# A change to a kernel

A Trainium2 kernel in raw Bass. Each change is traced through the code before it is run; then its result is given, and at the end why.

## The inputs

From the reference program:

~~~python
D_MODEL = 2048
BATCH = 1
SEQ = 256
DEPTH = 2
N_DIFF_HEADS = 4
DIFF_HEAD_DIM = 128
DIFF_V_DIM = 2 * DIFF_HEAD_DIM
N_DIFF_MAPS = 2 * N_DIFF_HEADS
Q_BLOCK = 128
N_RET_HEADS = 4
RET_KEY_DIM = 256
RET_V_DIM = 256
RET_CHUNK = 128
ROPE_BASE = 10000.0
NUM_BUCKETS = 32
MAX_DISTANCE = 128
POOL_WINDOWS = (2, 4, 8, 16)
N_POOL_GROUPS = 4
POOL_GROUP_DIM = D_MODEL // N_POOL_GROUPS
D_FF = 5632
CONV_WIDTH = 3
EPS = 1e-6
NEG_INF = -1e30
DIFF_QK_WIDTH = N_DIFF_HEADS * 2 * DIFF_HEAD_DIM
DIFF_V_WIDTH = N_DIFF_HEADS * DIFF_V_DIM
RET_QK_WIDTH = N_RET_HEADS * RET_KEY_DIM
RET_V_WIDTH = N_RET_HEADS * RET_V_DIM
IN_SPLITS = (DIFF_QK_WIDTH, DIFF_QK_WIDTH, DIFF_V_WIDTH,
             RET_QK_WIDTH, RET_QK_WIDTH, RET_V_WIDTH, RET_V_WIDTH)
IN_WIDTH = sum(IN_SPLITS)
MIX_WIDTH = DIFF_V_WIDTH + RET_V_WIDTH
N_PAR_LAYERS = (DEPTH + 1) // 2
N_POOL_LAYERS = DEPTH // 2
kernel_name = "hybrid_diffattn_retention_pool_convffn"
_drawn_inputs = setup_inputs
def setup_inputs(seed: int = 0) -> dict:
    key = jax.random.key(seed)
    ks = jax.random.split(key, 20)
    f32 = jnp.float32
    nrm = lambda k, shape, s: jax.random.normal(k, shape, f32) * s
    return {
        "x": nrm(ks[0], (BATCH, SEQ, D_MODEL), 1.0),
        "rel_bias": nrm(ks[1], (NUM_BUCKETS, N_DIFF_MAPS), 0.5),
        "mix_norm": 1.0 + nrm(ks[2], (DEPTH, D_MODEL), 0.02),
        "ffn_norm": 1.0 + nrm(ks[3], (DEPTH, D_MODEL), 0.02),
        "final_norm": 1.0 + nrm(ks[4], (D_MODEL,), 0.02),
        "w_in": nrm(ks[5], (N_PAR_LAYERS, D_MODEL, IN_WIDTH), D_MODEL ** -0.5),
        "w_out": nrm(ks[6], (N_PAR_LAYERS, MIX_WIDTH, D_MODEL), MIX_WIDTH ** -0.5),
        "lam_q1": nrm(ks[7], (N_PAR_LAYERS, DIFF_HEAD_DIM), 0.1),
        "lam_k1": nrm(ks[8], (N_PAR_LAYERS, DIFF_HEAD_DIM), 0.1),
        "lam_q2": nrm(ks[9], (N_PAR_LAYERS, DIFF_HEAD_DIM), 0.1),
        "lam_k2": nrm(ks[10], (N_PAR_LAYERS, DIFF_HEAD_DIM), 0.1),
        "diff_subln": 1.0 + nrm(ks[11], (N_PAR_LAYERS, DIFF_V_DIM), 0.02),
        "pool_w": nrm(ks[12], (N_POOL_LAYERS, N_POOL_GROUPS, POOL_GROUP_DIM, POOL_GROUP_DIM), POOL_GROUP_DIM ** -0.5),
        "pool_scale": 1.0 + nrm(ks[13], (N_POOL_LAYERS, D_MODEL), 0.02),
        "w_up": nrm(ks[14], (DEPTH, D_MODEL, 2 * D_FF), D_MODEL ** -0.5),
        "conv_w": nrm(ks[15], (DEPTH, CONV_WIDTH, 2 * D_FF), CONV_WIDTH ** -0.5),
        "conv_b": nrm(ks[16], (DEPTH, 2 * D_FF), 0.01),
        "w_down": nrm(ks[17], (DEPTH, D_FF, D_MODEL), D_FF ** -0.5),
    }
def setup_inputs(seed=0):
    import zlib
    import numpy as np
    out = dict(_drawn_inputs(seed))
    spreads = {}
    factors = {'ffn_norm': 3.319,
     'final_norm': 2.865,
     'lam_k1': 3.146,
     'lam_q2': 3.07,
     'diff_subln': 5.341,
     'pool_scale': 4.934,
     'conv_b': 6.905}
    for name, (base, spread) in spreads.items():
        noise = np.random.default_rng([zlib.crc32(name.encode()), seed]).standard_normal(out[name].shape)
        drawn = base * np.exp(spread * noise) if base else spread * noise
        out[name] = __import__('jax').numpy.asarray(drawn.astype(out[name].dtype))
    for name, factor in factors.items():
        out[name] = (out[name] * factor).astype(out[name].dtype)
    return out
~~~

## The kernel

This version passes the check below. Parts that the changes do not touch are left out, as marked.

~~~python
import math
from contextlib import ExitStack
import concourse.bass as bass
from concourse import mybir
ALU = mybir.AluOpType
ACT = mybir.ActivationFunctionType
AX = mybir.AxisListType
F32 = mybir.dt.float32
F32R = mybir.dt.float32r
P = 128
EPS = 1e-6
LAM_INIT = 0.8 - 0.6 * math.exp(-0.3 * 0)
POOL_WINDOWS = (2, 4, 8, 16)
RAW_SLOTS = 4
KT = 4
def trunk_kernel(nc, xT, rel_bias, norm_g, w_in, w_out, lam, subln, pool_w, pool_scale,
                 w_up, conv, w_down, bucket_onehot, rot_cos, rot_sin, decay, pool_matrix, ident_in, flip_in, outT):
    D, S = xT.shape
    DT = D // P
    DEPTH = w_up.shape[0]
    FF = w_down.shape[1]
    FT = FF // P
    COLS = KT * P
    PAIRS = FF // COLS
    DN_UNITS = FF // COLS
    DN_GROUPS = D // COLS
    UP_UNITS = D // COLS
    BD = rel_bias.shape[1]
# ... lines 29 to 37 left out
    ACCS = [(G, 2 * half, 4 * G + 2 * half, 2) for G, (_, kind) in enumerate(GROUPS) if kind == "f" for half in range(2)]
    ACCS += [(G, 0, 4 * G, 4) for G, (_, kind) in enumerate(GROUPS) if kind != "f"]
    ACCS.sort()
    ACC_AT = {a[2]: i for i, a in enumerate(ACCS)}
# ... lines 42 to 46 left out
    U_UP = [U_OUT + 16, 0]
    U_DN = [U_UP[0] + 8 * PAIRS, 0]
    U_POOL = U_DN[0] + DN_UNITS * DN_GROUPS
    U_UP[1] = U_POOL + 4
    U_DN[1] = U_UP[1] + 8 * PAIRS
    G_OUT = ACC_OUT[-1]
    G_UP = [G_OUT + 4, 0]
    G_DN = [G_UP[0] + 2 * PAIRS, 0]
    G_POOL = G_DN[0] + DN_GROUPS
    G_UP[1] = G_POOL + 4
    G_DN[1] = G_UP[1] + 2 * PAIRS
# ... lines 58 to 68 left out
    SQ_ADDS = [5, 5, 7, 5, 4]
    SQ_BASE = [sum(SQ_ADDS[:n]) for n in range(6)]
# ... lines 71 to 75 left out
    TURN = 32
    NEAR = [P + w for w in POOL_WINDOWS]
    ctx = ExitStack()
    with ctx:
        mixer = ExitStack()
        def sb(name, shape, dt=F32, stack=ctx):
            return stack.enter_context(nc.sbuf_tensor(name, shape, dt))
# ... lines 83 to 85 left out
        hi = sb("hi", [P, KT, COLS], F32R)
        lo = sb("lo", [P, KT, COLS], F32R)
        sqacc = sb("sqacc", [P, 4, S])
        sqt = sb("sqt", [P, 4, S])
        rstd = sb("rstd", [P, S + 2])
        rms = sb("rms", [P, S + 2])
        gains = sb("gains", [P, 5, DT])
# ... lines 93 to 95 left out
        ones = sb("ones", [P, P])
        eps = sb("eps", [P, 1])
        spare = sb("spare", [P, 1])
        ident = sb("ident", [P, P])
        with mixer:
# ... lines 101 to 103 left out
            bias = sb("bias", [P, BD, S], stack=mixer)
# ... lines 105 to 127 left out
        gate = bias
        CONSTS = [(relb[0:NB, :], rel_bias), (onehot[:, :], bucket_onehot), (lamv[:, :], lam),
                  (ident[:, :], ident_in), (flip[:, :], flip_in), (sub[:, :], subln)]
# ... lines 131 to 136 left out
        yv = sb("yv", [P, 4, S])
        yg = sb("yg", [P, 4, S])
        z_of = [t.rearrange("p (t k) s -> p t (k s)", t=2) for t in (yv, yg, u, yv)]
        ps = ctx.enter_context(nc.psum_tensor("ps", [P, 8, 512], F32))
        def sem(name):
            return ctx.enter_context(nc.semaphore(name))
# ... lines 143 to 147 left out
        table_in = sem("table_in")
        raw_full = [sem(f"raw_full{i}") for i in range(RAW_SLOTS)]
        hi_done = sem("hi_done")
        lo_done = sem("lo_done")
        w_used = sem("w_used")
        evacuated = sem("evacuated")
        h_hi = sem("h_hi")
# ... lines 155 to 162 stand in the diff
        setup = sem("setup")
        strip_mm = sem("strip_mm")
        strip_sb = sem("strip_sb")
        strip_out = sem("strip_out")
        bias_in = sem("bias_in")
        sqo_folded = sem("sqo_folded")
        lam_prod = sem("lam_prod")
# ... lines 170 to 197 left out
        x_half = sem("x_half")
# ... lines 199 to 209 left out
        quad_in = [sem(f"quad_in{i}") for i in range(4)]
        y0 = sem("y0")
        y1 = sem("y1")
        y2 = sem("y2")
        silu_done = sem("silu_done")
        gated = sem("gated")
        act_hi = sem("act_hi")
# ... lines 217 to 232 stand in the diff
        turned_v = yv[:, :, :].rearrange("p q e -> p (q e)")
# ... lines 234 to 239 stand in the diff
        def acc_banks(i):
            return ps[:, 2 * (i % 2):2 * (i % 2) + 2, :]
        def by_block(view):
            return view.rearrange("p t (b s) -> p t b s", b=2)
        def mirrored(view):
            return by_block(view)[:, :, :, ::-1]
        def acc_out(i):
            G, t, _, _ = ACCS[i]
            return gate[:, 4 * (G - 12) + t:4 * (G - 12) + t + 2, :]
        def wide_bank(G):
            return 4 - 4 * (G % 2)
# ... lines 251 to 256 left out
        def _(sp):
            def unit(view, k0, cols, u, slot, first):
                if first is not None:
                    sp.wait_ge(lo_done, first)
                sp.dma_start(raw[:, slot], view[:, k0:k0 + KT, cols]).then_inc(raw_full[slot], 16)
            def tiles(w):
                return w.rearrange("(k p) f -> p k f", p=P)
            def free_at(u, j):
                return KT * (u + (min(j - 2, 0) if j < RAW_SLOTS else j - 3))
            def move_quads(n):
                for k, G in enumerate(QUAD_GROUPS):
                    if n == 4 * G + 8:
                        sp.wait_ge(rows_turned, k + 1)
                        for b in range(4):
                            for q in range(4):
                                sp.dma_start(quads_u[q * TURN:(q + 1) * TURN, b * S:(b + 1) * S],
                                             turned_u[b * TURN:(b + 1) * TURN, q * S:(q + 1) * S]).then_inc(quad_there[b], 16)
            win = tiles(w_in[0])
            for n in range(U_OUT):
                c, kind = GROUPS[n // 4]
                move_quads(n)
                if kind == "f":
                    c += HALF * (n % 4 // 2)
                    sp.wait_ge(lo_done, KT * (n - 3))
# ... lines 281 to 283 left out
                if n == 9:
                    for dst, src in TABLES:
                        sp.dma_start(dst, src).then_inc(table_in, 16)
                if n < 2:
                    for kt in range(KT):
                        t = 4 * n + kt
                        if t:
                            sp.dma_start(x[:, t], tiles(xT)[:, t]).then_inc(x_piece(n, kt), 16)
                        sp.dma_start(raw[:, n, kt], win[:, t, c:c + COLS]).then_inc(w_piece(n, kt), 16)
                        if not t:
                            sp.dma_start(x[:, t], tiles(xT)[:, t]).then_inc(x_piece(n, kt), 16)
                    continue
                if n < 4:
                    sp.dma_start(x[:, 4 * n:4 * n + 4], tiles(xT)[:, 4 * n:4 * n + 4]).then_inc(x_in[n], 16)
                unit(win, 4 * (n % 4), slice(c, c + COLS), n, n % 4, KT * (n - 3) if n >= 4 else None)
                if n == 4:
                    for dst, src in CONSTS:
                        sp.dma_start(dst, src).then_inc(c_in, 16)
            wout = tiles(w_out[0])
            for n in range(16):
                g = n // 4
                if n in (8, 12):
                    sp.wait_ge(m_turned, n // 4 - 1)
                    for b in range(4):
                        for q in range(4):
                            sp.dma_start(quads_m[q * TURN:(q + 1) * TURN, b * S:(b + 1) * S],
                                         turned_m[b * TURN:(b + 1) * TURN, q * S:(q + 1) * S]).then_inc(m_in[b], 16)
                move_quads(U_OUT + n)
                unit(wout, 4 * (n % 4), slice(g * COLS, (g + 1) * COLS), U_OUT + n, n % 4, KT * (U_OUT + n - 3))
            for l in range(DEPTH):
                if l == 1:
                    for g in range(4):
                        unit(tiles(pool_w[0, g]), 0, slice(0, COLS), U_POOL + g, g, free_at(U_POOL, g))
                wup, wdn = tiles(w_up[l]), tiles(w_down[l])
                def up_units(i):
                    for gt in range(2):
                        for j in range(UP_UNITS):
                            n = U_UP[l] + 4 * gt + j
                            unit(wup, KT * j, bass.ds(i * COLS + gt * FF, COLS), n, j, i * (8 * KT) + KT * (n - 3))
                up_units(0)
                sp.wait_ge(evacuated, G_UP[l] + 1)
                for b in range(4):
                    for q in range(4):
                        sp.dma_start(quads_v[q * TURN:(q + 1) * TURN, b * S:(b + 1) * S],
# ... lines 328 to 347 stand in the diff
                for kt in range(KT):
                    pe.wait_ge(lo_done, base + KT * n + kt + 1)
                    if ready is not None:
                        ready(kt)
                    mv = moving(kt)
                    def wide(m):
                        pe.matmul(ps[:, bank + m, :], hi[:, kt, m * P:(m + 1) * P], mv, start=first and kt == 0,
                                  stop=False, skip_group_check=True)
                    def narrow(m):
                        return pe.matmul(ps[:, bank + m, S:2 * S], lo[:, kt, m * P:(m + 1) * P], mv[:, 0:S],
                                         start=False, stop=last and kt == KT - 1, skip_group_check=True)
                    if in_rows is None or kt in in_rows:
                        for row in (0, 2):
                            wide(row)
                            wide(row + 1)
                            narrow(row)
                            mm = narrow(row + 1)
                    else:
                        for m in range(4):
                            wide(m)
                            mm = narrow(m)
# ... lines 369 to 425 stand in the diff
                    for a in range(2):
                        mv = h[:, 8 * j + 2 * kt + a, :]
                        for m in range(2):
                            c = slice(a * HALF + m * P, a * HALF + (m + 1) * P)
                            pe.matmul(acc[:, m, :], hi[:, kt, c], mv, start=first and kt == 0 and a == 0, stop=False,
                                      skip_group_check=True)
                        for m in range(2):
                            c = slice(a * HALF + m * P, a * HALF + (m + 1) * P)
                            mm = pe.matmul(acc[:, m, S:2 * S], lo[:, kt, c], mv[:, 0:S], start=False,
                                           stop=last and kt == KT - 1 and a == 1, skip_group_check=True)
                    mm.then_inc(w_used, 1)
            def narrow_unit(n, acc, first, last):
                for kt in range(KT):
                    t = KT * n + kt
                    xh, xl = h[:, t, 0:S], h[:, t, S:2 * S]
                    pe.wait_ge(lo_done, t + 1)
                    pe.wait_ge(h_hi, t + 1)
                    for m in range(4):
                        c, out = slice(m * P, (m + 1) * P), acc[:, m // 2, (m % 2) * S:(m % 2 + 1) * S]
                        pe.matmul(out, hi[:, kt, c], xh, start=first and kt == 0 and m % 2 == 0, stop=False,
                                  skip_group_check=True)
                        pe.matmul(out, lo[:, kt, c], xh, start=False, stop=False, skip_group_check=True)
                    pe.wait_ge(h_lo, t + 1)
                    for m in range(4):
                        c, out = slice(m * P, (m + 1) * P), acc[:, m // 2, (m % 2) * S:(m % 2 + 1) * S]
                        mm = pe.matmul(out, hi[:, kt, c], xl, start=False, stop=last and kt == KT - 1,
                                       skip_group_check=True)
                    mm.then_inc(w_used, 1)
            def token_unit(n, acc, first, last, j, ready=None, src=h, base=0):
                for kt in range(KT):
                    pe.wait_ge(lo_done, base + KT * n + kt + 1)
                    if ready is not None:
                        ready(kt)
                    for t in range(2):
                        xh = src[:, KT * j + kt, t * P:(t + 1) * P]
                        xl = src[:, KT * j + kt, S + t * P:S + (t + 1) * P]
                        pe.matmul(acc[:, t, :], xh, hi[:, kt, :], start=first and kt == 0, stop=False,
                                  skip_group_check=True)
                        pe.matmul(acc[:, t, :], xh, lo[:, kt, :], start=False, stop=False, skip_group_check=True)
                        mm = pe.matmul(acc[:, t, :], xl, hi[:, kt, :], start=False, stop=last and kt == KT - 1,
                                       skip_group_check=True)
                    mm.then_inc(w_used, 1)
            def sum_squares(n, bank):
                pe.wait_ge(sq_added, SQ_BASE[n + 1])
                if n != 2:
                    mm = pe.matmul(ps[:, bank, 0:S], ones[:, :], sqacc[:, 0, :], start=True, stop=True,
                                   skip_group_check=True)
                if n in (0, 2):
                    for t in range(2):
                        mm = pe.matmul(ps[:, bank, S + t:S + t + 1], sqacc[:, 0, t * P:(t + 1) * P], ones[:, 0:1],
                                       start=n == 2 and t == 0, stop=True, skip_group_check=True)
                mm.then_inc(norm_sum, 1)
            def scores(a):
# ... lines 479 to 486 left out
                for m in range(2):
                    t = 2 * (a % 2) + m
                    pe.matmul(ps[:, 4 + m, 0:S], q[:, t, P:2 * P], k[:, t, :], start=True, stop=True,
                              skip_group_check=True)
                    mm = pe.matmul(ps[:, 4 + m, S:S + P], q[:, t, 0:P], k[:, t, 0:P], start=False, stop=True,
                                   skip_group_check=True)
                mm.then_inc(score_mm, 1)
            def turn(a):
# ... lines 495 to 497 left out
                for c in range(3):
                    mm = pe.matmul(ps[:, 6, c * P:(c + 1) * P], am[:, c * P:(c + 1) * P], flip[:, :], start=c == 0,
                                   stop=True, skip_group_check=True)
                mm.then_inc(turned, 1)
            def attend(a):
# ... lines 503 to 507 left out
                for t in range(2):
                    c = slice((a % 2) * HEAD_V + t * P, (a % 2) * HEAD_V + (t + 1) * P)
                    o = ps[:, 7, t * S:(t + 1) * S]
                    pe.matmul(o[:, 0:P], v[:, 0, c], amT[:, 2 * P:3 * P], start=t == 0, stop=True,
                              skip_group_check=True)
                    pe.matmul(o[:, P:2 * P], v[:, 0, c], amT[:, 0:P], start=False, stop=False, skip_group_check=True)
                    mm = pe.matmul(o[:, P:2 * P], v[:, 1, c], amT[:, P:2 * P], start=False, stop=True,
                                   skip_group_check=True)
                mm.then_inc(head_mm, 1)
            def head_squares(n):
# ... lines 518 to 522 left out
                pe.matmul(ps[:, 6, 0:S], ones[:, :], sqo[:, 0, :], start=True, stop=True,
                          skip_group_check=True).then_inc(ssq_mm, 1)
            def ret_scores(r):
# ... lines 526 to 531 left out
                for t in range(2):
                    i = 2 * (r % 2) + t
                    pe.matmul(ps[:, 4, 0:S], k[:, i, 0:P], q[:, i, :], start=t == 0, stop=t == 1,
                              skip_group_check=True)
                    mm = pe.matmul(ps[:, 4, S:S + P], k[:, i, P:2 * P], q[:, i, P:2 * P], start=False, stop=t == 1,
                                   skip_group_check=True)
                mm.then_inc(rscore_mm, 1)
            def retain(r):
# ... lines 540 to 543 left out
                for t in range(2):
# ... lines 545 to 547 left out
                    mm = pe.matmul(o[:, P:2 * P], v[:, 1, c], sc[:, 0, S:S + P], start=False, stop=True,
                                   skip_group_check=True)
# ... lines 550 to 556 left out
            for n in range(U_OUT):
                G, j = divmod(n, 4)
# ... lines 559 to 589 left out
            for g in range(4):
                G = G_OUT + g
                pe.wait_ge(evacuated, G - 1)
# ... lines 593 to 604 left out
            for l in range(DEPTH):
                if l == 1:
                    def pool_tokens(g):
# ... lines 608 to 611 left out
                        for m in range(4):
                            c = slice(m * P, (m + 1) * P)
                            out = ps[:, b + m // 2, (m % 2) * S:(m % 2 + 1) * S]
                            pe.matmul(out[:, 0:NEAR[g]], z[:, 0, c], pool_m[:, g, 0:NEAR[g]], start=m % 2 == 0, stop=False,
                                      skip_group_check=True)
                            mm = pe.matmul(out[:, P:2 * P], z[:, 1, c], pool_m[:, g, S:S + P], start=False, stop=True,
                                           skip_group_check=True)
                        mm.then_inc(pooled_mm, 1)
# ... lines 620 to 634 left out
                def up(i, first):
                    for gt in range(2):
                        G = G_UP[l] + gt
                        pe.wait_ge(evacuated, i * 2 + G - (2 if first and gt == 0 and l == 1 else 1))
                        for j in range(UP_UNITS):
                            def split(kt):
                                pe.wait_ge(h_lo, H_BASE[2 * l + 1] + KT * j + kt + 1)
                            token_unit(U_UP[l] + 4 * gt + j, ps[:, wide_bank(G):wide_bank(G) + 2, :], j == 0,
# ... lines 643 to 645 left out
                            if first and gt == 1 and j == 0:
                                sum_squares(2 * l + 1, wide_bank(G_UP[l]) + 3)
                up(0, True)
                pe.wait_ge(rms_done, 2 * l + 2)
                with pe.Fori(1, PAIRS) as i:
                    up(i, False)
                for g in range(DN_GROUPS):
                    G = G_DN[l] + g
                    pe.wait_ge(evacuated, G - 1)
# ... lines 655 to 667 stand in the diff
            def w_hi(n, base, slot, uses, between=None):
                sc_e.wait_ge(raw_full[slot], uses)
                for kt in range(KT):
                    if n:
                        sc_e.wait_ge(w_used, base + KT * (n - 1) + kt + 1)
                    a_.activation(hi[:, kt, :], raw[:, slot, kt, :], ACT.Copy).then_inc(hi_done, 1)
                    if between is not None:
                        between(kt)
            def h_one(g, m, gain):
                t = g * 4 + m
                a_.activation(h[:, t, 0:S], x[:, t, :], ACT.Copy, scale=gains[:, gain, t:t + 1]).then_inc(h_hi, 1)
# ... lines 679 to 693 left out
            def square(n, g):
                if g >= 2:
                    sc_e.wait_ge(sq_added, SQ_BASE[n] + g - 1)
# ... lines 697 to 699 left out
                a_.activation(dst[:, :, :], x[:, 4 * g:4 * g + 4, :], ACT.Square).then_inc(sq_ready, 1)
            def root(n, bank):
                sc_e.wait_ge(norm_sum, n + 1)
                w = NORM_COLS[n]
                a_.activation(rms[:, w], ps[:, bank, w], ACT.Sqrt, scale=1.0 / D, bias=eps[:, :]).then_inc(rms_done, 1)
            def exps(a):
                sc_e.wait_ge(negmaxed, a + 1)
                for b, cols in enumerate((slice(0, S), slice(S, S + P))):
                    for m in range(2):
                        i = 2 * b + m
                        a_.activation(sc[:, m, cols], sc[:, m, cols], ACT.Exp, bias=negmx[:, i:i + 1],
                                      accum_out=den[:, i:i + 1]).then_inc(exped, 1)
            def keep_turned(a):
# ... lines 713 to 715 left out
                a_.activation(amT[:, :], ps[:, 6, 0:384], ACT.Copy).then_inc(turned_sb, 1)
            def keep_head(n):
# ... lines 718 to 721 left out
                a_.activation(heads[:, 2 * i:2 * i + 2, :], ps[:, 7, :].rearrange("p (t s) -> p t s", t=2),
                              ACT.Copy).then_inc(head_kept, 1)
                if n:
                    sc_e.wait_ge(ssq_mm, n)
                a_.activation(sqo[:, :, :], ps[:, 7, :].rearrange("p (t s) -> p t s", t=2),
                              ACT.Square).then_inc(head_kept, 1)
            def head_root(lo_h, hi_h):
                sc_e.wait_ge(ssq_kept, hi_h)
                c = slice(lo_h % 4, lo_h % 4 + hi_h - lo_h)
                a_.activation(ssq[:, c, :], ssq[:, c, :], ACT.Sqrt, scale=1.0 / HEAD_V, bias=eps[:, :]).then_inc(head_rms, 1)
# ... lines 732 to 866 left out
            for l in range(DEPTH):
                if l == 1:
                    def project_out(g, ts=range(2)):
# ... lines 870 to 872 left out
                        for t in ts:
                            a_.activation(z_of[g][:, t, :], ps[:, POOL_BANKS[g] + t, :], ACT.Copy,
                                          scale=rstd[:, S + t:S + t + 1]).then_inc(z_ready, 1)
# ... lines 876 to 953 left out
                for j in range(DN_UNITS):
# ... lines 955 to 959 left out
                    w_hi(U_DN[l] + j, 0, j % 4, 16 * (R_DN[l][j % 4] + j // 4 + 1), spread)
                    if j == 0:
                        rows_away(G_DN[l] - 1)
# ... lines 963 to 966 left out
                def weigh(kt, g):
                    t = 4 * g - 4 + kt
                    sc_e.wait_ge(sq_ready, 4 * 4 + g)
                    a_.activation(x[:, t, :], x[:, t, :], ACT.Copy, scale=gains[:, 4, t:t + 1]).then_inc(weighted, 1)
                for g in range(1, DN_GROUPS):
                    for j in range(DN_UNITS):
# ... lines 973 to 976 left out
                        if j == 7 and l == 0 and g == 3:
                            a_.activation(spare[:, :], eps[:, :], ACT.Sqrt)
                        if j == 6 and l == 1:
                            between = lambda kt: weigh(kt, g)
                        w_hi(U_DN[l] + j, g * (DN_UNITS * KT), s, (g * DN_USES[s] + (R_DN[l][s] + j // 4 + 1)) * 16,
                             between)
                        if j == 5:
# ... lines 984 to 1009 stand in the diff
                for kt in kts:
                    ve.wait_ge(hi_done, base + KT * n + kt + 1)
                    ve.tensor_tensor(lo[:, kt, :], raw[:, slot, kt, :], hi[:, kt, :].bitcast(F32),
                                     ALU.subtract).then_inc(lo_done, 1)
                    if between is not None:
                        between(kt)
            def add_squares(n, g):
                ve.wait_ge(sq_ready, 4 * n + g + 1)
                if g > 1:
                    ve.wait_ge(sq_added, SQ_BASE[n] + g - 1)
                ve.tensor_tensor(sqacc[:, :, :], sqacc[:, :, :], sqt[:, :, :], ALU.add).then_inc(sq_added, 1)
            def fold_squares(n):
                ve.wait_ge(sq_added, SQ_BASE[n] + SQ_GROUPS[n] - 1)
                ve.tensor_tensor(sqacc[:, 0:2, :], sqacc[:, 0:2, :], sqacc[:, 2:4, :], ALU.add).then_inc(sq_added, 1)
                ve.wait_ge(sq_added, SQ_BASE[n] + SQ_GROUPS[n])
                ve.tensor_tensor(sqacc[:, 0, :], sqacc[:, 0, :], sqacc[:, 1, :], ALU.add).then_inc(sq_added, 1)
            def fold_last(step):
                if step == 0:
                    ve.wait_ge(sq_ready, 4 * 3)
                    ve.tensor_tensor(sqt[:, 0:2, :], sqt[:, 0:2, :], sqt[:, 2:4, :], ALU.add).then_inc(sq_added, 1)
                if step == 1:
                    ve.wait_ge(sq_added, SQ_BASE[3] - 2)
                    ve.tensor_tensor(sqt[:, 0, :], sqt[:, 0, :], sqt[:, 1, :], ALU.add).then_inc(sq_added, 1)
                if step == 2:
                    ve.wait_ge(sq_added, SQ_BASE[3] - 1)
                    ve.tensor_tensor(sqacc[:, 0, :], sqacc[:, 0, :], sqt[:, 0, :], ALU.add).then_inc(sq_added, 1)
            def h_lo_group(n, g, gain, ms=range(4)):
                for m in ms:
                    t = 4 * g + m
                    ve.wait_ge(h_hi, H_BASE[n] + t + 1)
                    ve.scalar_tensor_tensor(h[:, t, S:2 * S], x[:, t, :], gains[:, gain, t:t + 1],
                                            h[:, t, 0:S].bitcast(F32), ALU.mult, ALU.subtract).then_inc(h_lo, 1)
# ... lines 1042 to 1052 left out
            def take_out(i):
                G, t, n, units = ACCS[i]
                acc = acc_banks(i)
                kind = GROUPS[G][1]
                if kind == "t":
                    ve.wait_ge(w_used, KT * (n + units))
# ... lines 1059 to 1067 left out
                ve.tensor_tensor(dst, dst, acc[:, :, S:2 * S], ALU.add).then_inc(half_sum, 1)
                ve.wait_ge(half_sum, halves)
                ve.tensor_tensor(dst, dst, rstd_2, ALU.mult).then_inc(evacuated, 1)
            def turn_rows(G):
                ve.wait_ge(w_used, KT * (4 * G + 4))
                rows = acc_banks(ACC_AT[4 * G]).rearrange("p t (m q f) -> p q (t m) f", m=4, q=4)
# ... lines 1074 to 1368 left out
            def add_down(l, g):
                ve.wait_ge(w_used, KT * (U_DN[l] + DN_UNITS * (g + 1)))
                b, xs = wide_bank(G_DN[l] + g), x[:, 4 * g:4 * g + 4, :]
# ... lines 1372 to 1374 left out
            for l in range(DEPTH):
                if l == 1:
                    def pool_out(g):
                        ve.wait_ge(pooled_mm, g + 1)
                        b = POOL_BANKS[g]
                        for m in range(4):
                            t = 4 * g + m
                            last = ve.scalar_tensor_tensor(x[:, t, :], ps[:, b + m // 2, (m % 2) * S:(m % 2 + 1) * S],
# ... lines 1383 to 1452 left out
                for j in range(DN_UNITS):
                    w_lo(U_DN[l] + j, 0, j % 4)
                    if j == 0:
                        turn_up(KT * U_DN[l], G_DN[l] - 1)
# ... lines 1457 to 1469 left out
                for g in range(1, DN_GROUPS):
                    for j in range(DN_UNITS):
                        between = None
                        if 1 <= j <= 4:
                            between = lambda kt: turn_down(l, g - 1, 4 * (j - 1) + kt)
                        if j == 7 and l == 0:
                            between = lambda kt: h_lo_group(2, g - 1, 2, [kt])
                        w_lo(U_DN[l] + DN_UNITS * g + j, 0, j % 4, between=between)
                        if j == 4:
                            add_turned(l, g - 1)
                        if j == 8 and g > 1:
# ... lines 1481 to 1508 stand in the diff
            rot_n = [0]
            def rotate(buf, i):
                t1, t2 = buf[:, 2 * i, :], buf[:, 2 * i + 1, :]
                def mark(ins):
                    ins.then_inc(rotA, 1)
                    rot_n[0] += 1
                if rot_n[0]:
                    pool_e.wait_ge(rotated, rot_n[0])
                g_.tensor_tensor(rot[:, 0, :], t1, cos[:, :], ALU.mult)
                g_.tensor_tensor(rot[:, 1, :], t2, sin[:, :], ALU.mult)
                g_.tensor_tensor(rot[:, 2, :], t1, sin[:, :], ALU.mult)
                mark(g_.tensor_tensor(t2, t2, cos[:, :], ALU.mult))
                pool_e.wait_ge(rotA, rot_n[0])
                g_.tensor_tensor(t1, rot[:, 0, :], rot[:, 1, :], ALU.subtract)
                g_.tensor_tensor(t2, rot[:, 2, :], t2, ALU.add).then_inc(rotated, 1)
            pool_e.wait_ge(table_in, 16 * N_TABLE)
            for part in range(2):
                pool_e.wait_ge(evacuated, 10 + 5 * part + 2)
                rotate(qb[part], 0)
                rotate(qb[part], 1)
# ... lines 1529 to 1540 stand in the diff
    dist = 255 - np.arange(span)
    d = np.maximum(dist, 0)
    large = 16 + (np.log(np.maximum(d, 1).astype(np.float32) / np.float32(16)) / np.float32(math.log(max_dist / 16))
                  * np.float32(nb - 16)).astype(np.int32)
    bucket = np.where(d < 16, d, np.minimum(large, nb - 1))
    onehot = np.zeros((nb + 1, span), np.float32)
    onehot[bucket[dist >= 0], np.nonzero(dist >= 0)[0]] = 1.0
    onehot[nb, dist < 0] = -1e30
# ... lines 1549 to 1556 left out
    return {
# ... lines 1558 to 1562 left out
        "ident": np.eye(128, dtype=np.float32),
# ... lines 1564 to 1570 left out
    S = a["x"].shape[1]
# ... lines 1572 to 1607 left out
~~~

## The check

Each version is built for the chip and then run in the instruction-level simulator with its race detector on. The run must end, and the outputs must be finite and agree with the reference within bounds. A version can fail by a data race, a semaphore race, a deadlock, NaN or inf, wrong values, a read of memory that it has not written, or a refusal by the build. The simulator fills memory that was never written with NaN and refuses most reads of bytes that still belong to an earlier tile.

## Change 1, to the kernel above

~~~diff
--- before.py
+++ after.py
@@ -155,8 +155,6 @@
         h_lo = sem("h_lo")
         sq_ready = sem("sq_ready")
         sq_added = sem("sq_added")
-        sq_folded = sem("sq_folded")
-        early_added = sem("early_added")
         norm_sum = sem("norm_sum")
         rms_done = sem("rms_done")
         rstd_ready = sem("rstd_ready")
@@ -217,16 +215,23 @@
         act_lo = sem("act_lo")
         z_ready = sem("z_ready")
         pooled_mm = sem("pooled_mm")
-        last_added = sem("last_added")
         weighted = sem("weighted")
-        out_pool = sem("out_pool")
+        x_rows = sem("x_rows")
+        x_there = [sem(f"x_there{i}") for i in range(4)]
         tail_mm = sem("tail_mm")
-        mean_mm = sem("mean_mm")
+        base_mm = sem("base_mm")
+        base_ready = sem("base_ready")
+        rows_added = sem("rows_added")
+        rows_squared = sem("rows_squared")
         token_rms = sem("token_rms")
         token_rstd = sem("token_rstd")
         rstd_mm = sem("rstd_mm")
         rstd_copied = sem("rstd_copied")
+        scaler = sem("scaler")
+        columns_mm = sem("columns_mm")
+        columns_out = sem("columns_out")
         out_ready = sem("out_ready")
+        out_pool = sem("out_pool")
         out_done = sem("out_done")
         turned_u = sqt[:, :, :].rearrange("p q e -> p (q e)")
         quads_u = sqacc[:, :, :].rearrange("p q e -> p (q e)")
@@ -234,6 +239,10 @@
         quads_v = yg[:, :, :].rearrange("p q e -> p (q e)")
         turned_m = qb[0][:, :, :].rearrange("p q e -> p (q e)")
         quads_m = qb[1][:, :, :].rearrange("p q e -> p (q e)")
+        x_turned_rows = yv[:, :, :].rearrange("p q e -> p (q e)")
+        x_tok = x[:, 12:16, :].rearrange("p q e -> p (q e)")
+        y_tok = u[:, :, :].rearrange("p (t k) s -> p t (k s)", t=2)
+        token = [slice(t * P, (t + 1) * P) for t in range(2)]
         rstd_b = rstd[:, 0:S]
         rstd_2 = rstd_b.unsqueeze(1).to_broadcast([P, 2, S])
         rstd_4 = rstd_b.unsqueeze(1).to_broadcast([P, 4, S])
@@ -328,20 +337,41 @@
                                      turned_v[b * TURN:(b + 1) * TURN, q * S:(q + 1) * S]).then_inc(v_there[b], 16)
                 with sp.Fori(1, PAIRS) as i:
                     up_units(i)
-                with sp.Fori(0, DN_GROUPS) as g:
+                def down_unit(g, j):
+                    unit(wdn, KT * j, bass.ds(g * COLS, COLS), U_DN[l], j % 4,
+                         g * (DN_UNITS * KT) + free_at(U_DN[l], j))
+                if l == 1:
+                    for g in range(2):
+                        for j in range(DN_UNITS):
+                            down_unit(g, j)
+                            if g == 1 and j == 4:
+                                sp.wait_ge(x_rows, 1)
+                                for b in range(4):
+                                    for q in range(4):
+                                        sp.dma_start(x_tok[b * TURN:(b + 1) * TURN, q * S:(q + 1) * S],
+                                                     x_turned_rows[q * TURN:(q + 1) * TURN, b * S:(b + 1) * S]
+                                                     ).then_inc(x_there[b], 16)
+                with sp.Fori(2 * l, DN_GROUPS) as g:
                     for j in range(DN_UNITS):
-                        unit(wdn, KT * j, bass.ds(g * COLS, COLS), U_DN[l], j % 4,
-                             g * (DN_UNITS * KT) + free_at(U_DN[l], j))
+                        down_unit(g, j)
             out_k = outT.rearrange("(k p) s -> p k s", p=P)
-            sp.wait_ge(out_ready, 1)
-            sp.dma_start(out_k[:, 4:6], x[:, 4:6]).then_inc(out_done, 16)
-            sp.wait_ge(out_ready, 3)
-            sp.dma_start(out_k[:, 8:12], x[:, 8:12]).then_inc(out_done, 16)
-            sp.wait_ge(out_pool, 1)
-            sp.dma_start(out_k[:, 0:4], x[:, 0:4]).then_inc(out_done, 16)
-            sp.wait_ge(out_ready, 5)
-            sp.dma_start(out_k[:, 14:16], x[:, 14:16]).then_inc(out_done, 16)
-            sp.wait_ge(out_done, 16 * 6)
+            def rows_out_of(t, g):
+                src = yg[:, :, token[t]] if g == 3 else x[:, 4 * g:4 * g + 4, token[t]]
+                sp.dma_start(out_k[:, 4 * g:4 * g + 4, token[t]], src).then_inc(out_done, 16)
+            for t in range(2):
+                sp.wait_ge(out_ready, 2 * t + 1)
+                rows_out_of(t, 0)
+                if t:
+                    sp.wait_ge(columns_out, 8)
+                    rows_out_of(1, 3)
+                sp.wait_ge(out_ready, 2 * t + 2)
+                rows_out_of(t, 1)
+                sp.wait_ge(out_pool, t + 1)
+                rows_out_of(t, 2)
+                if not t:
+                    sp.wait_ge(columns_out, 4)
+                    rows_out_of(0, 3)
+            sp.wait_ge(out_done, 16 * 8)
         @block.tensor
         def _(pe):
             def wide_unit(n, base, bank, first, last, moving, ready=None, in_rows=None):
@@ -369,57 +399,33 @@
                     mm.then_inc(w_used, 1)
             def opening(j):
                 return (0, 3) if j == 0 else ()
-            def last_unit(n, bank, spare_bank):
-                def moving(kt):
-                    return act[:, KT * (DN_UNITS - 1) + kt, :]
-                def wide(kt, m):
-                    pe.matmul(ps[:, bank + m, :], hi[:, kt, m * P:(m + 1) * P], moving(kt), start=False, stop=False,
-                              skip_group_check=True)
-                def narrow(kt, m, stop):
-                    return pe.matmul(ps[:, bank + m, S:2 * S], lo[:, kt, m * P:(m + 1) * P], moving(kt)[:, 0:S],
-                                     start=False, stop=stop, skip_group_check=True)
-                def folded(kt):
-                    out, c = ps[:, spare_bank, 0:S], slice(3 * P, 4 * P)
-                    pe.matmul(out, hi[:, kt, c], moving(kt)[:, 0:S], start=kt == 0, stop=False, skip_group_check=True)
-                    pe.matmul(out, hi[:, kt, c], moving(kt)[:, S:2 * S], start=False, stop=False, skip_group_check=True)
-                    return pe.matmul(out, lo[:, kt, c], moving(kt)[:, 0:S], start=False, stop=kt == KT - 1,
-                                     skip_group_check=True)
-                pe.wait_ge(lo_done, KT * n + 1)
-                wide(0, 0)
-                wide(0, 1)
-                narrow(0, 0, False)
-                narrow(0, 1, False)
-                wide(0, 2)
-                narrow(0, 2, False)
+            def last_unit(n, acc, bank):
+                pe.wait_ge(sq_added, SQ_BASE[5])
                 pe.wait_ge(evacuated, G_DN[1] + 3)
-                folded(0)
-                pe.wait_ge(lo_done, KT * (n + 1))
-                for m in range(3):
-                    wide(1, m)
-                    wide(2, m)
-                    narrow(1, m, False)
-                    narrow(2, m, False)
-                    wide(3, m)
-                    narrow(3, m, True).then_inc(tail_mm, 1)
-                for kt in range(1, KT):
-                    mm = folded(kt)
-                mm.then_inc(tail_mm, 1)
-            def final_mean(bank):
-                pe.wait_ge(sq_folded, 1)
-                for i in range(4):
-                    if i:
-                        pe.wait_ge(sq_ready, 4 * 4 + 4 + i)
-                    part = sqt[:, i, :] if i else sqacc[:, 0, :]
-                    for t in range(2):
-                        mm = pe.matmul(ps[:, bank, t:t + 1], part[:, t * P:(t + 1) * P], ones[:, 0:1],
-                                       start=i == 0 and t == 0, stop=i == 3, skip_group_check=True)
-                mm.then_inc(mean_mm, 1)
-                pe.wait_ge(token_rstd, 1)
-                for copy in range(2):
-                    for t in range(2):
-                        mm = pe.matmul(ps[:, bank + 1 + copy, t * P:(t + 1) * P], rms[:, 2 + t:3 + t].to_broadcast([P, P]),
-                                       ident[:, :], start=t == 0, stop=True, skip_group_check=True)
-                    mm.then_inc(rstd_mm, 1)
+                for t in range(2):
+                    mm = pe.matmul(ps[:, bank, t:t + 1], sqacc[:, 0, token[t]], ones[:, 0:1], start=t == 0, stop=True,
+                                   skip_group_check=True)
+                mm.then_inc(base_mm, 1)
+                for t in range(2):
+                    for kt in range(KT):
+                        if not t:
+                            pe.wait_ge(lo_done, KT * n + kt + 1)
+                        k = KT * (DN_UNITS - 1) + kt
+                        xh, xl = act[:, k, t * P:(t + 1) * P], act[:, k, S + t * P:S + (t + 1) * P]
+                        pe.matmul(acc[:, t, :], xh, hi[:, kt, :], start=False, stop=False, skip_group_check=True)
+                        pe.matmul(acc[:, t, :], xh, lo[:, kt, :], start=False, stop=False, skip_group_check=True)
+                        mm = pe.matmul(acc[:, t, :], xl, hi[:, kt, :], start=False, stop=kt == KT - 1, skip_group_check=True)
+                    mm.then_inc(tail_mm, 1)
+            def last_norm(bank, spare_banks):
+                for t in range(2):
+                    pe.wait_ge(token_rstd, t + 1)
+                    pe.matmul(ps[:, spare_banks[t], 0:P], rms[:, 2 + t:3 + t].to_broadcast([P, P]), ident[:, :], start=True,
+                              stop=True, skip_group_check=True).then_inc(rstd_mm, 1)
+                    pe.wait_ge(scaler, t + 1)
+                    for m in range(4):
+                        mm = pe.matmul(ps[:, bank + t, m * P:(m + 1) * P], y_tok[:, t, m * P:(m + 1) * P], yv[:, t, 0:P],
+                                       start=m == 0, stop=True, skip_group_check=True)
+                    mm.then_inc(columns_mm, 1)
             def half_unit(n, acc, first, last, j):
                 for kt in range(KT):
                     pe.wait_ge(lo_done, KT * n + kt + 1)
@@ -655,13 +661,13 @@
                     for j in range(DN_UNITS):
                         n, whole = U_DN[l] + DN_UNITS * g + j, j == DN_UNITS - 1
                         pe.wait_ge(act_lo, l * PAIRS + j + 1)
-                        if g < DN_GROUPS - 1:
+                        if l == 1 and g == DN_GROUPS - 1 and whole:
+                            last_unit(n, ps[:, wide_bank(G):wide_bank(G) + 2, :], wide_bank(G + 1))
+                        elif l == 1 or g < DN_GROUPS - 1:
                             token_unit(n, ps[:, wide_bank(G):wide_bank(G) + 2, :], j == 0, whole, j, None, act)
-                        elif l == 0 or not whole:
+                        else:
                             wide_unit(n, 0, wide_bank(G), j == 0, whole, lambda kt: act[:, KT * j + kt, :], None, opening(j))
-                        else:
-                            last_unit(n, wide_bank(G_DN[1] + 3), wide_bank(G_DN[1] + 4) + 3)
-            final_mean(wide_bank(G_DN[1] + 4))
+            last_norm(wide_bank(G_DN[1] + 4) + 2, (wide_bank(G_DN[1] + 4) + 1, wide_bank(G_DN[1] + 3) + 2))
         @block.scalar
         def _(sc_e):
             a_ = nc.scalar
@@ -984,26 +990,29 @@
                             sc_e.wait_ge(evacuated, g + G_DN[l])
                             square(2 * l + 2, g - 1)
             a_.activation(spare[:, :], eps[:, :], ACT.Sqrt)
-            sc_e.wait_ge(sq_added, SQ_BASE[4] + 2)
-            for m in range(4):
-                t = 12 + m
-                sc_e.wait_ge(last_added, m + 1)
-                a_.activation(sqt[:, m, :], x[:, t, :], ACT.Square).then_inc(sq_ready, 1)
-                if m:
-                    sc_e.wait_ge(sq_ready, 4 * 4 + 3 + m)
-                    a_.activation(x[:, t - 1, :], x[:, t - 1, :], ACT.Copy, scale=gains[:, 4, t - 1:t]).then_inc(weighted, 1)
-            sc_e.wait_ge(mean_mm, 1)
-            a_.activation(rms[:, 0:2], ps[:, wide_bank(G_DN[1] + 4), 0:2], ACT.Sqrt, scale=1.0 / D,
-                          bias=eps[:, :]).then_inc(token_rms, 1)
-            sc_e.wait_ge(sq_ready, 4 * 4 + 3 + 4)
-            a_.activation(x[:, 15, :], x[:, 15, :], ACT.Copy, scale=gains[:, 4, 15:16]).then_inc(weighted, 1)
-            sc_e.wait_ge(rstd_mm, 2)
-            a_.activation(rstd_b, ps[:, wide_bank(G_DN[1] + 4) + 2, 0:S], ACT.Copy).then_inc(rstd_copied, 1)
-            out_k = outT.rearrange("(k p) s -> p k s", p=P)
-            sc_e.wait_ge(out_ready, 2)
-            sc_e.dma_start(out_k[:, 6:8], x[:, 6:8]).then_inc(out_done, 16)
-            sc_e.wait_ge(out_ready, 4)
-            sc_e.dma_start(out_k[:, 12:14], x[:, 12:14]).then_inc(out_done, 16)
+            def token_root(t):
+                sc_e.wait_ge(rows_added, t + 1)
+                a_.activation(sqt[:, 2 * t:2 * t + 2, :].rearrange("p k s -> p (k s)"), y_tok[:, t, :], ACT.Square,
+                              accum_out=rms[:, 6 + t:7 + t]).then_inc(rows_squared, 1)
+                sc_e.wait_ge(rows_squared, t + 1)
+                sc_e.wait_ge(base_ready, 1)
+                a_.activation(rms[:, t:t + 1], rms[:, 6 + t:7 + t], ACT.Sqrt, scale=1.0 / D,
+                              bias=rms[:, 4 + t:5 + t]).then_inc(token_rms, 1)
+            def copy_rstd(t):
+                sc_e.wait_ge(rstd_mm, t + 1)
+                bank = (wide_bank(G_DN[1] + 4) + 1, wide_bank(G_DN[1] + 3) + 2)[t]
+                a_.activation(rstd[:, token[t]], ps[:, bank, 0:P], ACT.Copy).then_inc(rstd_copied, 1)
+            def weigh_columns(t):
+                sc_e.wait_ge(columns_mm, t + 1)
+                for m in range(4):
+                    a_.activation(yg[:, m, token[t]], ps[:, wide_bank(G_DN[1] + 4) + 2 + t, m * P:(m + 1) * P], ACT.Copy,
+                                  scale=gains[:, 4, 12 + m:13 + m]).then_inc(columns_out, 1)
+            token_root(0)
+            copy_rstd(0)
+            token_root(1)
+            weigh_columns(0)
+            copy_rstd(1)
+            weigh_columns(1)
         @block.vector
         def _(ve):
             def w_lo(n, base, slot, kts=range(KT), between=None):
@@ -1481,28 +1490,39 @@
                             add_squares(2 * l + 2, g - 1)
                         if j == 9 and g == 3:
                             fold_squares(2 * l + 2)
-            xs, b = x[:, 15, :], wide_bank(G_DN[1] + 3) + 3
-            ve.wait_ge(w_used, KT * (U_DN[1] + DN_UNITS * DN_GROUPS - 1))
-            ve.tensor_tensor(xs, ps[:, b, 0:S], xs, ALU.add).then_inc(early_added, 1)
-            ve.wait_ge(early_added, 1)
-            ve.tensor_tensor(xs, ps[:, b, S:2 * S], xs, ALU.add).then_inc(early_added, 1)
-            for m in range(3):
-                b, xs = wide_bank(G_DN[1] + 3) + m, x[:, 12 + m, :]
-                ve.wait_ge(tail_mm, m + 1)
-                ve.tensor_tensor(xs, ps[:, b, 0:S], xs, ALU.add).then_inc(x_half, 1)
-                ve.wait_ge(x_half, 3 + m + 1)
-                ve.tensor_tensor(xs, ps[:, b, S:2 * S], xs, ALU.add).then_inc(last_added, 1)
-            ve.wait_ge(tail_mm, 4)
-            ve.wait_ge(early_added, 2)
-            ve.tensor_tensor(x[:, 15, :], ps[:, wide_bank(G_DN[1] + 4) + 3, 0:S], x[:, 15, :], ALU.add).then_inc(last_added, 1)
-            ve.wait_ge(token_rms, 1)
-            ve.reciprocal(rms[:, 2:4], rms[:, 0:2]).then_inc(token_rstd, 1)
-            rstd_ps = ps[:, wide_bank(G_DN[1] + 4) + 1, 0:S]
-            ve.wait_ge(rstd_mm, 1)
-            ve.wait_ge(weighted, DT)
-            for t, many in ((4, 2), (6, 2), (8, 4), (12, 2), (14, 2)):
-                ve.tensor_tensor(x[:, t:t + many, :], rstd_ps.unsqueeze(1).to_broadcast([P, many, S]),
-                                 x[:, t:t + many, :], ALU.mult).then_inc(out_ready, 1)
+                        if l == 1 and g == 1 and j == 0:
+                            ve.transpose(x_turned_rows.rearrange("p (b k c) -> p b k c", b=4, k=8),
+                                         x[:, 12:16, :].rearrange("p m (t b s) -> p b (m t) s", t=2, b=4)).then_inc(x_rows, 1)
+            def add_rows(t):
+                ve.wait_ge(tail_mm, t + 1)
+                rows = ps[:, wide_bank(G_DN[1] + 3) + t, :].rearrange("p (m q c) -> p q m c", m=4, q=4)
+                old = x_tok.rearrange("p (q m t c) -> p t q m c", q=4, m=4, t=2)[:, t]
+                ve.tensor_tensor(y_tok[:, t, :].rearrange("p (m q c) -> p q m c", m=4, q=4), rows, old,
+                                 ALU.add).then_inc(rows_added, 1)
+            def token_inverse(t):
+                ve.wait_ge(token_rms, t + 1)
+                ve.reciprocal(rms[:, 2 + t:3 + t], rms[:, t:t + 1]).then_inc(token_rstd, 1)
+                ve.wait_ge(token_rstd, t + 1)
+                ve.tensor_scalar(yv[:, t, 0:P], ident[:, :], rms[:, 2 + t:3 + t], None, ALU.mult).then_inc(scaler, 1)
+            def scale_columns(t, g):
+                ve.wait_ge(rstd_mm, t + 1)
+                ve.wait_ge(weighted, 12)
+                bank = (wide_bank(G_DN[1] + 4) + 1, wide_bank(G_DN[1] + 3) + 2)[t]
+                xs = x[:, 4 * g:4 * g + 4, token[t]]
+                ve.tensor_tensor(xs, ps[:, bank, 0:P].unsqueeze(1).to_broadcast([P, 4, P]), xs, ALU.mult).then_inc(out_ready, 1)
+            ve.wait_ge(base_mm, 1)
+            ve.tensor_scalar(rms[:, 4:6], ps[:, wide_bank(G_DN[1] + 4), 0:2], 1.0 / D, EPS, ALU.mult, ALU.add
+                             ).then_inc(base_ready, 1)
+            for b in range(4):
+                ve.wait_ge(x_there[b], 64)
+            add_rows(0)
+            token_inverse(0)
+            add_rows(1)
+            scale_columns(0, 0)
+            scale_columns(0, 1)
+            token_inverse(1)
+            scale_columns(1, 0)
+            scale_columns(1, 1)
         @block.gpsimd
         def _(pool_e):
             g_ = nc.gpsimd
@@ -1529,12 +1549,11 @@
                 pool_e.wait_ge(evacuated, 10 + 5 * part + 4)
                 rotate(kb[part], 0)
                 rotate(kb[part], 1)
-            pool_e.wait_ge(sq_added, SQ_BASE[5])
-            pool_e.wait_ge(sq_ready, 4 * 4 + 4)
-            g_.tensor_tensor(sqacc[:, 0, :], sqacc[:, 0, :], sqt[:, 0, :], ALU.add).then_inc(sq_folded, 1)
-            pool_e.wait_ge(weighted, 4)
-            pool_e.wait_ge(rstd_copied, 1)
-            g_.tensor_tensor(x[:, 0:4, :], x[:, 0:4, :], rstd_4, ALU.mult).then_inc(out_pool, 1)
+            pool_e.wait_ge(weighted, 12)
+            for t in range(2):
+                pool_e.wait_ge(rstd_copied, t + 1)
+                g_.tensor_tensor(x[:, 8:12, token[t]], x[:, 8:12, token[t]],
+                                 rstd[:, token[t]].unsqueeze(1).to_broadcast([P, 4, P]), ALU.mult).then_inc(out_pool, 1)
 def _constants(S):
     import numpy as np
     nb, max_dist, span = 32, 128, 384
~~~

### Trace

1. The hunks in order.
- Semaphores: `sq_folded`, `early_added`, `last_added`, `mean_mm` go; `x_rows`, `x_there[0..3]`, `base_mm`, `base_ready`, `rows_added`, `rows_squared`, `scaler`, `columns_mm`, `columns_out` arrive.
- Views: `x_turned_rows` (yv), `x_tok` (x[:,12:16]), `y_tok` (u), `token`.
- SP: layer 1 unrolls down groups 0 and 1, adds 16 DMAs yv to x_tok, then `Fori(2*l, 4)`; eight output DMAs.
- PE: new `last_unit` and `last_norm`; layer 1 group 3 becomes token-major.
- ACT: `token_root`, `copy_rstd`, `weigh_columns`.
- DVE: `transpose` of x[:,12:16] into yv; `add_rows`, `token_inverse`, `scale_columns`.
- Pool: scales x[:,8:12] per token half.

2. Numbers. PAIRS = DN_UNITS = 5632/512 = 11. G_DN[1] = G_OUT + 4 + 22 + 4 + 4 + 22 = G_OUT + 56; the parity of G_OUT is left out. Call B = wide_bank(G_DN[1]+3) and B' = wide_bank(G_DN[1]+4); they are 0 and 4 in some order. Use: acc B, B+1; base sums B'; rstd B'+1 and B+2; columns B'+2, B'+3. All six roles are distinct banks. Every matmul group opens its own bank with `start=True`, later columns are disjoint, and acc was started by `token_unit` at j == 0. No start clears a live group.

3. SP against DVE progress. SP waits `x_rows` after issuing unit g=1, j=4. DVE raises it after `w_lo` of g=1, j=0, which needs only unit j=0. No cycle. `down_unit` keeps the old `free_at` thresholds with Python g. Output count: 4 DMAs per t, 8 × 16 = 128, equal to `16 * 8`.

4. Layout. The Trainium skill, "VectorE: DVE Perf Modes", states that the DVE transpose works on 32×32 blocks. Input element: partition 32q+f, free (b, m t, s). Output: partition 32q+s, free (b, k, f), 4×8×32 = 1024. The DMA moves partition block q, columns b·256, to partition block b, columns q·256. So x_tok[32b+s, (q m t c)] is token t·128+32b+s, feature m·128+32q+c. `old` uses "(q m t c)" and `rows` uses "(m q c)": the indices agree.

5. Is the DMA into x_tok ordered after readers of x[:,12:16]? The transpose read is closed by `x_rows`. Four DMAs per `x_there[b]` give 64, and DVE waits for all 64. ACT `square` and `weigh` in layer 1's down loop touch groups g−1 = 0..2, tiles 0..11 only. The earlier writers of x[:,12:16] (pool_out, layer 1) are on DVE, far earlier in its stream; the layer 1 norm readers precede the later up matmuls, which precede `w_used` waits that DVE passes.

6. yv as transpose destination. yv is `turned_v`, source of the quads DMAs in the up phase. Does the down phase also use yv? DVE runs `turn_down(l, g-1, …)` for 1 ≤ j ≤ 4 and `add_turned` at j == 4; their bodies are left out, so their buffers cannot be named. If yv were their scratch, the write at g=1, j=1 would meet the SP DMA reads; no printed line shows that. The last `turn_up` runs at g=0, j=0, and `rows_away(G_DN[l]-1)` moves it; its consumers feed `act_lo` l·11+11, which PE waits on at g=0, j=10. DVE's transpose follows `w_lo` of g=1, j=0, which waits `hi_done`, which waits `w_used` of unit g=0, j=10. That chain orders it after `act_lo` 22, hence after the last use of yv for the up result. The later write `yv[:, t, 0:P]` follows the `x_there` waits: closed.

7. `last_unit` first wait: `sq_added >= SQ_BASE[5]` = 5+5+7+5+4 = 26. Norm 4 has three groups: two `add_squares` and two folds give 4, from 22 to 26. The fold is at DVE g=3, j=9; its squares come from ACT at j == 5. Neither needs PE unit j=10. PE then waits `lo_done` for unit 10, which DVE gives after the fold. No cycle. The removed Pool code waited for the same 26, so the count is reached.

8. `evacuated >= G_DN[1]+3` frees the banks of group 2 (B' side); it was present before and covers B'..B'+3 writes. B+2 was last used at most by group 1, covered by the same counter.

9. PSUM readers. B': PE write, `base_mm`, DVE read. B+t: `tail_mm` t+1, DVE reads B while PE writes B+1, a different bank. B'+2+t: `columns_mm`, ACT only. B'+1 (t=0): ACT `copy_rstd(0)` waits `rstd_mm >= 1` and reads `ps[:, bank, 0:P]`; DVE `scale_columns(0, g)` waits `rstd_mm >= 1` and `weighted >= 12` and reads the same `ps[:, bank, 0:P]`. Is one ordered after the other? DVE before it has passed `token_rms >= 1` (before `copy_rstd(0)` in ACT's stream) and `tail_mm >= 2`; it never waits on `rstd_copied`. ACT has passed `rows_added >= 1` and `rstd_mm`, whose DVE source `token_rstd` precedes `scale_columns`. Nothing orders the two reads.

10. Same question for t=1, bank B+2. `copy_rstd(1)` waits `rstd_mm >= 2`, after `weigh_columns(0)`, which waits `columns_mm >= 1` (from `scaler` 1). `scale_columns(1, 0)` waits `rstd_mm >= 2` after `token_rms >= 2`, raised before `copy_rstd(1)`. Again unordered, and both are released by one increment. The Trainium skill, "PSUM — Partial Sum Buffer", states that two engines on one bank and quadrant collide, ScalarE read with VectorE read included. The removed `final_mean` wrote two copies, `bank + 1 + copy`, one for DVE (B'+1) and one for ACT (B'+2); the new code has one copy per token half for both engines. This is a bank conflict on all 128 partitions.

11. Remaining places. `rms` columns: 4:6 written by DVE, `base_ready`; 6+t by the accumulator, `rows_squared` waited before the read; t then 2+t via `token_rms`, `token_rstd`. Bias = base/D + EPS, scale 1/D: the right mean. sqt overwrite in `token_root` follows `rows_added`, which follows `add_squares` on DVE. `weighted` reaches 12 from three groups of four. `columns_out`: 4 per t, waited 4 and 8. `out_ready`: 4 increments, waited 1 to 4. Pool reads rstd in SBUF after `rstd_copied`. Matmul `y_tok` [128 tokens,128] against diag(rstd) gives feature-major scaled columns, then gain 12+m. The dtype of `u` is left out; `z_of` already feeds it to a matmul with the same view. The transpose has a 4-dimensional pattern with 32-element inner runs; the Trainium skill does not say whether the build limits that form.

12. Weighing. No deadlock or wrong index was found. The printed fault is the unordered ACT and DVE reads of banks B'+1 and B+2, absent a wait on every schedule. Below it rank a possible yv reuse in unprinted down-phase lines and a build refusal of the transpose. The forecast is a failure by PSUM bank conflict at `copy_rstd(0)` against `scale_columns(0, 0)`.

Verdict before the run: it fails with a data race (chance of passing: 17 in 100).

### Result

The version failed with a data race.

~~~text
PsumBankConflict: PSUM bank conflict (core 0): DVE READ(ps) and the earlier Activation READ(ps) both use PSUM bank 5, partitions 0-31, and nothing orders them: the earlier instruction is Activation instruction #1968 and engine DVE is only synchronized with Activation instructions through #1967.
Prior Instruction I-9919 : ACT Activation wait:S[rstd_mm]>=1 out=[dt.float32@rstd_set:[[258, 128], [1, 128]]] in=[dt.float32@ps_set+2560:[[4096, 128], [1, 128]], 0, 1, 0] func=ActivationFunctionType.Copy  update:S[rstd_copied]++1
Current Instruction I-13052 : DVE TensorTensor wait:S[weighted]>=12 out=[dt.float32@x_set:[[4096, 128], [256, 4], [1, 128]]] in=[dt.float32@ps_set+2560:[[4096, 128], [0, 4], [1, 128]], dt.float32@x_set:[[4096, 128], [256, 4], [1, 128]]] op=AluOpType.mult  update:S[out_ready]++1
~~~

## Trying a fix

Steps 9 and 10 found this fault. Offset 2560 is 5 × 512, so bank 5 is B'+1: I-9919 is `copy_rstd(0)`, I-13052 is `scale_columns(0, 0)`. Bank B+2 repeats it for t=1. DVE must wait for `rstd_copied`; one wait in `scale_columns` mends both.

~~~diff
--- before.py
+++ after.py
@@ -1507,4 +1507,5 @@
             def scale_columns(t, g):
                 ve.wait_ge(rstd_mm, t + 1)
+                ve.wait_ge(rstd_copied, t + 1)
                 ve.wait_ge(weighted, 12)
                 bank = (wide_bank(G_DN[1] + 4) + 1, wide_bank(G_DN[1] + 3) + 2)[t]
~~~

Each DVE read now follows the ACT read of its bank. No cycle appears: `copy_rstd(0)` needs only `token_inverse(0)`, and `copy_rstd(1)` needs `rows_added` 2, `scaler` 1 and `token_rstd` 2, all raised by DVE before `scale_columns(1, 0)`. The second `rstd_copied` increment follows the first wait through `token_rstd`. Counts and banks are unchanged. The remaining risk is a fault hidden behind the first, such as reuse of `yg` or `u` in left-out lines. Chance of passing: 87 in 100.

The patched version passed the check.

The pass confirms that the added `rstd_copied` wait closes both shared banks in the simulator; the patched version was not run on a chip. The patch cures the fault. It gives up overlap: `scale_columns(1, 0)` now also waits behind `weigh_columns(0)`. "DVE must wait" is too strong, since separate copies would also do. "needs only `token_inverse(0)`" is false: `rstd_mm` 1 also needs PE to issue both halves of `last_unit` first.

## Why change 1 failed

The Trainium skill, "PSUM — Partial Sum Buffer", gives the rule: two engines on one bank and quadrant collide, read against read included, and colliding readers mostly get wrong data. On a chip the run would raise a collision error, and could return wrong values, whenever the two reads overlap. The old `final_mean` was safe through `for copy in range(2)`, one bank per engine.

The trace in hindsight. The forecast was right: step 9 found the exact pair, and step 10 supplied the read-against-read rule and the dropped second copy. One count is false: step 2 says "All six roles are distinct banks", but it lists seven banks (B, B+1, B+2 and B' to B'+3); they are distinct. The failing run stopped before it could show the t = 1 fault of step 10. Steps 6, 8 ("last used at most by group 1") and 11 (dtype of `u`) rested on left-out lines. The build accepted the transpose. The patched version keeps the yv use and the layout of step 4, so those doubts close in the simulator.

To carry over. When a change merges PSUM copies or gives a PSUM result a second reader, list the engines that read each bank. ScalarE and VectorE reads of one bank and quadrant need a wait between them or separate banks, even when both already wait on the matmul.
